# A change to a kernel

A Trainium2 kernel in raw Bass. Each change is traced through the code before it is run; then its result is given, and at the end why.

## The inputs

From the reference program:

~~~python
D_MODEL = 1024
BATCH = 1
SEQ = 512
DEPTH = 2
HG_HEADS = 4
HG_DK = 128
HG_DV = 128
HG_WIDTH = HG_HEADS * HG_DK
HG_CHUNK = 64
AT_HEADS = 8
AT_KV_HEADS = 2
AT_HEAD_DIM = 64
AT_WIDTH = AT_HEADS * AT_HEAD_DIM
AT_KV_WIDTH = AT_KV_HEADS * AT_HEAD_DIM
WINDOW = 128
ATT_BLOCK = 128
N_BRANCH = 2
D_FF = 2816
N_NORMS = 6
EPS = 1e-6
IN_SIZES = (HG_WIDTH, HG_WIDTH, HG_WIDTH, HG_WIDTH,
            AT_WIDTH, AT_KV_WIDTH, AT_KV_WIDTH, D_MODEL, D_MODEL)
D_IN = sum(IN_SIZES)
IN_SPLITS = tuple(int(v) for v in np.cumsum(IN_SIZES)[:-1])
D_BRANCH = 512
D_MIX = 3 * D_BRANCH
A_HEADS = 4
A_QK_DIM = 64
A_V_DIM = 2 * A_QK_DIM
A_QK_COLS = A_HEADS * 2 * A_QK_DIM
A_V_COLS = A_HEADS * A_V_DIM
B_HEADS = 4
B_QK_DIM = 64
B_V_DIM = 128
B_QK_COLS = B_HEADS * B_QK_DIM
B_V_COLS = B_HEADS * B_V_DIM
RET_CHUNK = 128
ROPE_BASE = 10000.0
C_GROUPS = 4
C_GROUP_DIM = D_BRANCH // C_GROUPS
POOL_WINDOWS = (2, 4, 8, 16)
NUM_BUCKETS = 32
MAX_DISTANCE = 128
Q_BLOCK = 128
def setup_inputs(seed=0):
    out = dict(first_inputs(seed))
    for name, value in second_inputs(seed + 1).items():
        if name != "x":
            out[name + "_2"] = value
    return out
def setup_inputs(seed=0):
    import zlib
    import numpy as np
    out = dict(_drawn_inputs(seed))
    spreads = {}
    factors = {'attn_sinks': 2.673, 'diff_subln_w_2': 5.914, 'pool_scale_2': 2.741, 'rel_bias_2': 5.241}
    for name, (base, spread) in spreads.items():
        noise = np.random.default_rng([zlib.crc32(name.encode()), seed]).standard_normal(out[name].shape)
        drawn = base * np.exp(spread * noise) if base else spread * noise
        out[name] = __import__('jax').numpy.asarray(drawn.astype(out[name].dtype))
    for name, factor in factors.items():
        out[name] = (out[name] * factor).astype(out[name].dtype)
    return out
~~~

## The kernel

This version passes the check below. Parts that the changes do not touch are left out, as marked.

~~~python
from contextlib import ExitStack, contextmanager
import numpy as np
import concourse.bass as bass
from concourse import mybir
F32 = mybir.dt.float32
F16 = mybir.dt.float16
I8 = mybir.dt.int8
ALU = mybir.AluOpType
ACT = mybir.ActivationFunctionType
AX = mybir.AxisListType
P = 128
T = 512
D = 1024
KD = D // P
DEPTH = 2
# ... lines 16 to 18 left out
EPS = 1e-6
NB = T // P
# ... lines 21 to 23 left out
WSCALE = 1024.0
ASCALE = 64.0
DS = 1.0 / (WSCALE * ASCALE)
# ... lines 27 to 30 left out
C_NEXT2, C_SUBLN, C_PSCALE, C_LAMI, C_OMLAMI, C_DECAY, C_DL, NP2 = 0, 8, 9, 13, 14, 15, 23, 279
A_HEADS = B_HEADS = 4
POOL_WINDOWS = (2, 4, 8, 16)
PAD = 8
TW = T + 3 * P
MIX_ORDER = [("hf", 0), ("hq", 0), ("hi", 0), ("hf", 1), ("hq", 1), ("hg", 0), ("hi", 1), ("hg", 1), ("ak", 0), ("av", 0)] \
    + [("aq", c) for c in range(4)] + [("gate", n) for n in range(8)]
MIX_COL = dict(hq=0, hf=512, hi=1024, hg=1536, aq=2048, ak=2560, av=2688, gate=2816)
MIX_UNITS = len(MIX_ORDER)
MIX_SLOTS = [()] * 3 + [(0,), (1, 2), (3, 4), (5, 6), (7, 8), (9,), (10,), (11,), (12,), (13,), (14,)] + [(q, q + 1) for q in range(15, 31, 2)]
LAST_SLOTS = range(31, 34)
MIX2_ORDER = [("aq", 0), ("ak", 0), ("av", 0), ("aq", 1), ("ak", 1), ("ag", 0), ("av", 1), ("ag", 1), ("cu", 0), ("cu", 1),
              ("bq", 0), ("bk", 0), ("bg", 0), ("bv", 0), ("bg", 1), ("bv", 1), ("cg", 0), ("cg", 1)]
MIX2_COL = dict(aq=0, ak=512, av=1024, ag=1536, bq=2048, bk=2304, bv=2560, bg=3072, cu=3584, cg=4096)
MIX2_UNITS = len(MIX2_ORDER)
# ... lines 46 to 56 stand in the diff
    def __init__(self, **start):
        self.base, self.n, self.l, self.per, self.j, self.jper = dict(start), {}, 0, {}, 0, {}
    def next(self, name, by=1):
        self.n[name] = self.n.get(name, 0) + by
        return self.now(name)
    def now(self, name):
        v = self.base.get(name, 0) + self.n.get(name, 0)
        if self.per.get(name):
            v = self.l * self.per[name] + v
        if self.jper.get(name):
            v = self.j * self.jper[name] + v
        return v
    def at(self, name, count):
        return self.now(name) - self.n.get(name, 0) + count
    @contextmanager
    def layers(self, reg, per, count=DEPTH):
        for k, v in self.n.items():
            self.base[k] = self.base.get(k, 0) + v
        self.n, self.l, self.per = {}, reg, per
        yield
        bad = {k: v for k, v in self.n.items() if per.get(k) != v}
        assert not bad, f"per layer: {bad}"
        for k, v in per.items():
            self.base[k] = self.base.get(k, 0) + v * count
        self.n, self.l, self.per = {}, 0, {}
    @contextmanager
    def steps(self, reg, count, per):
        start = dict(self.n)
        self.j, self.jper = reg, per
        yield
        for k, v in self.n.items():
            assert v - start.get(k, 0) == per.get(k, 0), (k, v - start.get(k, 0))
            self.n[k] = start.get(k, 0) + count * per.get(k, 0)
        self.j, self.jper = 0, {}
def build_program(nc, a, out):
    with ExitStack() as ctx:
        def sb(name, shape, dt=F32):
            return ctx.enter_context(nc.sbuf_tensor(name, shape, dt))
        def sem(name):
            return ctx.enter_context(nc.semaphore(name))
# ... lines 97 to 100 left out
        ta, tb, tc = sb("ta", [P, 2, T]), sb("tb", [P, 2, T]), sb("tc", [P, 2, T])
        sq = sb("sq", [P, 2, T])
        sqsum = sb("sqsum", [P, T])
        r_post, r_pre, r_tok = sb("r_post", [P, T]), sb("r_pre", [P, T]), sb("r_tok", [P, NB])
# ... lines 105 to 107 left out
        eps = sb("eps", [P, 4])
# ... lines 109 to 111 left out
        g0 = sb("g0", [P, KD])
        small = sb("small", [P, 64])
        pk2, lp2 = sb("pk2", [P, DEPTH, NP2]), sb("lp2", [P, NP2])
        poolw = sb("poolw", [P, 4, P])
        arena = sb("arena", [P, 26048])
        scratch = nc.dram_tensor("rel_scratch", [A_HEADS, 2 * T], F32, kind="Internal").ap()
# ... lines 118 to 126 left out
        hq, hk, hG, hV, hgs = f32(0, 4, T), f32(8, 4, T), f32(16, 4, T), f32(24, NB, T), f32(32, 4, T)
        aq, ak, av = f32(40, 4, T), f32(48, T), f32(50.5, NB, P)
        gates = f32(53, 16, T)
        lev = f32(85, 4, T)
        S = f32(93, NB, T)
# ... lines 132 to 136 left out
        daq, dak, dV, dgs = f32(0, 4, T), f32(8, 4, T), f32(16, NB, T), f32(24, 4, T)
        bq, bk, bV, bgs = f32(32, 2, T), f32(36, 2, T), f32(40, NB, T), f32(48, 4, T)
        cu, cgs = f32(56, 4, T + 2 * PAD), f32(64.25, 4, T)
        toep = f32(72.25, A_HEADS, TW)
        dec, dec2 = f32(86.25, TW), f32(89.75, TW)
        AT = f32(93.25, NB, T)
# ... lines 143 to 148 left out
        lad = [v[:].rearrange("p a b -> p (a b)")[:, 0:T + 2 * PAD] for v in (ta, tb)]
        wsum = f32(24, 4, T)
        pu = [ctx.enter_context(nc.psum_tensor(f"pu{i}", [P, T], F32)) for i in range(4)]
        pm = [ctx.enter_context(nc.psum_tensor(f"pm{i}", [P, T], F32)) for i in range(4)]
# ... lines 153 to 158 left out
        evac = sem("evac")
        y_free = sem("y_free")
        pre_act = sem("pre_act")
        act_done = sem("act_done")
        a_ready = sem("a_ready")
# ... lines 164 to 166 left out
        ss_ready = sem("ss_ready")
        rt_ready = sem("rt_ready")
        x_ready = sem("x_ready")
        hh_ready = sem("hh_ready")
        h_ready = sem("h_ready")
# ... lines 172 to 181 left out
        o_rt = sem("o_rt")
        o_ready = sem("o_ready")
        sc_done = sem("sc_done")
        mx_ready = sem("mx_ready")
        ex_done = sem("ex_done")
        p_ready = sem("p_ready")
        pt_done = sem("pt_done")
# ... lines 189 to 203 left out
        dec_pre = sem("dec_pre")
        dec_done = sem("dec_done")
# ... lines 206 to 216 left out
        def _(sp):
            t = Tally()
            for dst, src in ((cst[:], "cst"), (mask_in, "mask"), (pk1[:], "pk1"), (g0[:], "g0"), (pk2[:], "pk2"),
                             (rel_hot, "rel_hot"), (rel_tab, "rel_bias")):
                sp.dma_start(dst, a[src]).then_inc(consts, 16)
# ... lines 222 to 249 left out
            with sp.Fori(0, DEPTH) as l, t.layers(l, PER1):
                ffn(l, 0)
                for i, (kind, part) in enumerate(MIX_ORDER):
# ... lines 253 to 258 left out
                    else:
                        n = P if kind in ("ak", "av") else 256
                        first = MIX_COL[kind] + part * n
# ... lines 262 to 273 left out
            sp.wait_ge(x_ready, 24 * DEPTH - 8)
# ... lines 275 to 277 left out
            with sp.Fori(0, DEPTH) as l, t.layers(l, PER2):
                for n, (kind, part) in enumerate(MIX2_ORDER):
                    first = MIX2_COL[kind] + part * 256
# ... lines 281 to 298 left out
        def _(pe):
# ... lines 300 to 308 left out
            def unit_ready(banks=True):
                pe.wait_ge(split, t.next("split"))
                if banks:
                    pe.wait_ge(evac, t.next("evac"))
            def pre_norm():
# ... lines 314 to 317 left out
                last.then_inc(ss_ready, 1)
            def post_norm():
                pe.wait_ge(sq_added, t.now("sq_added"))
                nc.tensor.matmul(pm[2][:], ones[:], sqsum[:], start=True, stop=True).then_inc(ss_ready, 1)
            def up_unit(s):
                unit_ready()
                for k in range(KD):
                    pe.wait_ge(h_ready, t.now("h_ready") + k + 1)
# ... lines 326 to 328 left out
            def ffn():
# ... lines 330 to 336 left out
                with pe.Fori(0, KD // 2) as j, t.steps(j, KD // 2, dict(split=4, y_free=2, sq_added=2)):
                    for jj in range(2):
                        pe.wait_ge(y_free, t.next("y_free"))
                        t.next("sq_added")
                        for s in range(2):
                            unit_ready(banks=False)
                            if s:
                                pe.wait_ge(a_ready, t.now("a_ready") + KF)
                            else:
                                pe.wait_ge(a_ready, t.now("a_ready") + HALF_F)
# ... lines 347 to 388 left out
            def attn_scores(n):
# ... lines 390 to 399 left out
                last.then_inc(sc_done, 1)
            def attn_transpose(n):
                pe.wait_ge(p_ready, t.next("p_ready"))
# ... lines 403 to 406 left out
                last.then_inc(pt_done, 1)
# ... lines 408 to 435 left out
            def col_half(s, e, width):
                for k in range(KD):
                    pe.wait_ge(h_ready, t.now("h_ready") + k + 1)
# ... lines 439 to 453 left out
            def mixer():
                for n, (kind, _) in enumerate(MIX_ORDER):
# ... lines 456 to 458 left out
                    if kind in ("hi", "av"):
                        token_unit(s, 256 if kind == "hi" else P).then_inc(unit_done, 1)
# ... lines 461 to 476 left out
                for n in range(4):
                    s = n % 2
                    unit_ready()
                    if n == 0:
                        pe.wait_ge(evac, t.now("evac") + 1)
                    banks = pm if s else pu
# ... lines 483 to 501 left out
            def scores2(i):
# ... lines 503 to 506 left out
                if i % 4 == 3 and i > 3:
                    pe.wait_ge(o_rt, t.next("o_rt"))
# ... lines 509 to 512 left out
                last.then_inc(sc_done, 1)
            def transpose2(i):
                pe.wait_ge(p_ready, t.next("p_ready"))
# ... lines 516 to 519 left out
                last.then_inc(pt_done, 1)
# ... lines 521 to 527 left out
            def retention_scores(hd):
                r, c = slice(64 * (hd % 2), 64 * (hd % 2) + 64), hd // 2
                if hd:
                    pe.wait_ge(o_rt, t.next("o_rt"))
                for b in range(NB):
                    nc.tensor.matmul(pm[b][:], bk[r, c, b * P:(b + 1) * P], bq[r, c], start=True, stop=True).then_inc(ret_done, 1)
            def mixer2_slot(q):
                if q < 16:
                    scores2(q)
                if q in (5, 9, 13, 17):
                    pe.wait_ge(pt_ready, t.next("pt_ready", 4))
                    pe.wait_ge(p_ready, t.now("p_ready"))
                    if q < 17:
                        pe.wait_ge(p_ready, t.now("p_ready") + 1)
# ... lines 542 to 546 left out
                if q == 19:
                    pe.wait_ge(o_rt, t.next("o_rt"))
# ... lines 549 to 560 left out
                if 21 <= q <= 27 and q % 2 == 1:
                    pe.wait_ge(ret_ready, t.next("ret_ready", NB))
                    if q in (21, 25):
                        pe.wait_ge(evac, t.at("evac", 2 + MIX2_ORDER.index(("bv", (q - 21) // 4)) + 1))
                    head_out2(pm[0], bV, (q - 21) // 2)
                if q == 29:
                    pe.wait_ge(o_rt, t.next("o_rt"))
# ... lines 568 to 571 left out
            def mixer2():
                for n, (kind, _) in enumerate(MIX2_ORDER):
# ... lines 574 to 576 left out
                    if kind in ("av", "bv"):
# ... lines 578 to 587 left out
                t.next("h_ready", KD)
                for q in LAST2_SLOTS:
                    mixer2_slot(q)
                for n in range(KD):
                    s = n % 2
                    unit_ready()
                    for k in range(12):
                        if n == 0:
                            pe.wait_ge(m_ready, t.now("m_ready") + k + 1)
                        last = product(pu[2 * s][:], *weights(s, k * P), out2_hi[k], out2_lo[k], k == 0, k == 11)
# ... lines 598 to 606 left out
            pe.wait_ge(rt_ready, PER1["rt_ready"] * DEPTH)
# ... lines 608 to 621 left out
        def _(v):
            t = Tally(unit_done=2)
            V = nc.vector
            v.sem_inc(split, 2)
            v.sem_inc(evac, 2)
            v.sem_inc(y_free, 2)
            v.sem_inc(unit_done, 2)
            v.sem_inc(sq_added, 2)
            v.sem_inc(lev_taken, 2)
# ... lines 631 to 637 stand in the diff
            V.tensor_scalar(pk1[:, :, C_GN1:C_GN3], pk1[:, :, C_GN1:C_GN3], 0.5, None, ALU.mult)
            V.tensor_scalar(pk1[:, :, C_HG:C_HG + 1], pk1[:, :, C_HG:C_HG + 1], ASCALE, None, ALU.mult)
            V.tensor_scalar(g0[:], g0[:], ASCALE, None, ALU.mult)
            V.tensor_scalar(pk2[:, :, 0:C_LAMI], pk2[:, :, 0:C_LAMI], ASCALE, None, ALU.mult)
            V.tensor_copy(mask[:], mask_in)
            v.wait_ge(rel_done, 1)
# ... lines 644 to 650 left out
            V.tensor_tensor(small[:, 8:12], b1, small[:, 0:4], ALU.subtract).then_inc(pre_act, 1)
            v.wait_ge(act_done, t.next("act_done"))
            V.tensor_tensor(small[:, 4:8], small[:, 12:16], small[:, 16:20], ALU.add)
            v.drain()
            V.reciprocal(small[:, 4:8], small[:, 4:8])
# ... lines 656 to 660 left out
            v.drain()
            def lo(s):
                v.wait_ge(hi_split, t.next("hi_split"))
                V.scalar_tensor_tensor(out=w_lo[:, s], in0=stage[:, s], scalar=WSCALE, in1=w_hi[:, s],
                                       op0=ALU.mult, op1=ALU.subtract).then_inc(split, 1)
            def split_h(c, gain):
# ... lines 667 to 681 stand in the diff
                    V.scalar_tensor_tensor(out=x[:, c], in0=ta[:, c % 2], scalar=lp[:, col + c:col + c + 1], in1=x[:, c],
                                           op0=ALU.mult, op1=ALU.add).then_inc(x_ready, 1)
# ... lines 684 to 695 stand in the diff
                V.scalar_tensor_tensor(out=tb[:, s], in0=tc[:, s], scalar=ASCALE, in1=tb[:, s], op0=ALU.mult, op1=ALU.mult)
                v.drain()
                V.tensor_copy(a_hi[:, f], tb[:, s].unsqueeze(1))
                v.drain()
                V.tensor_tensor(a_lo[:, f], tb[:, s].unsqueeze(1), a_hi[:, f], ALU.subtract).then_inc(a_ready, 1)
            def ffn(col, hcol):
                for s in range(2):
                    up_evac(bass.ds(s, 1), s, first=s == 0)
                with v.Fori(0, KF // 2 - 1) as j, t.steps(j, KF // 2 - 1, dict(unit_done=2, hi_split=2, act_done=2)):
                    for s in range(2):
                        up_evac(bass.ds(j * 2 + (2 + s), 1), s)
                with v.Fori(0, KD // 2) as j, t.steps(j, KD // 2, dict(unit_done=4, hi_split=4)):
# ... lines 708 to 723 left out
            def decayed(p):
# ... lines 725 to 727 left out
                q, k = hq[:, hd], hk[:, hd]
# ... lines 729 to 738 left out
            def merge(i):
# ... lines 740 to 742 left out
                V.copy_predicated(S[:, :, 0:P], mask[:, i].unsqueeze(1).to_broadcast([P, NB, P]),
                                  pm[i % 2][:].rearrange("p (b c) -> p b c", b=NB)).then_inc(lev_taken, 1)
            def level(p):
# ... lines 746 to 750 left out
                    if i == 0 and hd:
                        v.wait_ge(o_done, t.next("o_done"))
                    merge(i)
                else:
                    v.wait_ge(off_done, t.next("off_done"))
                if p + 2 < 32:
# ... lines 757 to 764 stand in the diff
                v.drain()
                V.tensor_copy(ohg_hi[hd], tc[:, 0])
                v.drain()
                V.tensor_tensor(ohg_lo[hd], tc[:, 0], ohg_hi[hd], ALU.subtract).then_inc(o_ready, 1)
            def attn_softmax(n):
                w = P if n == 0 else 2 * P
                v.wait_ge(sc_done, t.next("sc_done"))
# ... lines 772 to 781 left out
                V.tensor_tensor(small[:, 16:24], lp[:, C_SINK:C_SINK + 8], small[:, 0:8], ALU.subtract).then_inc(mx_ready, 1)
                v.wait_ge(ex_done, t.next("ex_done"))
                V.tensor_tensor(small[:, 24:32], small[:, 24:32], small[:, 16:24], ALU.add)
                v.drain()
                V.reciprocal(small[:, 24:32], small[:, 24:32])
# ... lines 787 to 789 left out
                last.then_inc(p_ready, 1)
            def attn_low(n):
                v.wait_ge(at_hi, t.next("at_hi"))
                c = slice(n * P, (n + 1) * P)
                V.scalar_tensor_tensor(out=oat_lo[:, :, c], in0=pm[0][:].rearrange("p (c t) -> p c t", c=4), scalar=ASCALE, in1=oat_hi[:, :, c],
                                       op0=ALU.mult, op1=ALU.subtract).then_inc(at_ready, 1)
            def mixer_slot(q):
                hd, step = divmod(q, 5)
                if hd < HG_HEADS:
# ... lines 799 to 801 left out
                    elif step == 3:
# ... lines 803 to 811 left out
                        attn_softmax(n)
                    if step == 2:
                        attn_low(n)
            def mixer():
                pending = False
                for n, (kind, part) in enumerate(MIX_ORDER):
# ... lines 818 to 824 stand in the diff
                    if kind in ("hi", "av"):
# ... lines 826 to 843 stand in the diff
                        for e in range(2):
                            c = 2 * part + e
                            V.tensor_scalar(ta[:, e], tb[:, e], lp[:, C_OMLB + c:C_OMLB + c + 1], lp[:, C_LB + c:C_LB + c + 1], ALU.mult, ALU.add)
                            V.tensor_scalar(hk[:, c], tc[:, e], lp[:, C_OMLB + c:C_OMLB + c + 1], None, ALU.mult)
                        v.drain()
                        V.tensor_scalar(ta[:], ta[:], 2.0 ** -64, None, ALU.max).then_inc(pre_act, 1)
                        v.wait_ge(act_done, t.next("act_done"))
                        for e in range(2):
                            for b in range(NB):
                                V.tensor_tensor_scan(hG[:, 2 * part + e, b * P:(b + 1) * P], ones[:], tb[:, e, b * P:(b + 1) * P], 0.0, ALU.mult, ALU.add)
                        pending = False
                    if n == 2:
                        v.drain()
                        v.wait_ge(s_clear, t.next("s_clear"))
                        exponents(0)
                        exponents(1)
# ... lines 860 to 869 stand in the diff
                    v.wait_ge(unit_done, t.next("unit_done"))
                    for e in range(2):
                        c = 2 * n + e
                        V.scalar_tensor_tensor(out=ta[:, e], in0=banks[2 * e][:], scalar=DS, in1=gates[:, c], op0=ALU.mult, op1=ALU.mult)
                        last = V.scalar_tensor_tensor(out=tb[:, e], in0=banks[2 * e + 1][:], scalar=DS, in1=gates[:, KD + c], op0=ALU.mult, op1=ALU.mult)
                    last.then_inc(evac, 1)
                    v.drain()
                    V.tensor_tensor(tc[:], ta[:], tb[:], ALU.add)
                    v.drain()
                    V.tensor_scalar(mx_hi[:, 2 * n:2 * n + 2], tc[:], ASCALE, None, ALU.mult)
                    v.drain()
                    for e in range(2):
                        V.scalar_tensor_tensor(out=mx_lo[:, 2 * n + e], in0=tc[:, e], scalar=ASCALE, in1=mx_hi[:, 2 * n + e],
# ... lines 883 to 885 left out
                for n in range(4):
                    s = n % 2
                    v.wait_ge(unit_done, t.next("unit_done"))
                    V.tensor_scalar(y[:, 2 * n], pu[2 * s][:], DS, None, ALU.mult)
                    V.tensor_scalar(y[:, 2 * n + 1], pu[2 * s + 1][:], DS, None, ALU.mult).then_inc(evac, 1)
# ... lines 891 to 893 left out
            def layer_scalars():
                z = lp2[:, C_DECAY:C_DECAY + 8]
                lams = lp2[:, C_DL:C_DL + 256].rearrange("p (a b d) -> p a b d", a=2, b=2)
                V.scalar_tensor_tensor(out=small[:, 0:8], in0=z, scalar=-1.0, in1=z, op0=ALU.mult, op1=ALU.min)
                prod = r_post[:, 0:128].rearrange("p (a d) -> p a d", a=2)
                V.tensor_tensor(prod, lams[:, :, 0], lams[:, :, 1], ALU.mult)
                v.drain()
                V.reduce_sum(small[:, 8:10], prod, AX.X).then_inc(pre_act, 1)
                v.wait_ge(act_done, t.next("act_done"))
# ... lines 903 to 905 left out
                V.tensor_scalar(small[:, 24:32], small[:, 16:24], 1.0, None, ALU.subtract).then_inc(pre_act, 1)
                V.tensor_tensor(small[:, 11:12], small[:, 10:11], lp2[:, C_LAMI:C_LAMI + 1], ALU.subtract)
                V.tensor_tensor(small[:, 12:13], lp2[:, C_SUBLN:C_SUBLN + 1], lp2[:, C_OMLAMI:C_OMLAMI + 1], ALU.mult)
# ... lines 909 to 912 left out
                V.reciprocal(small[:, 24:32], small[:, 24:32])
                v.drain()
                v.wait_ge(act_done, t.next("act_done"))
# ... lines 916 to 926 left out
            def decay_exponents(hd):
# ... lines 928 to 932 left out
                V.tensor_tensor(dec, dec, dec2, ALU.add).then_inc(dec_pre, 1)
            def softmax2(i):
                hd, b = divmod(i, NB)
                Lm = tb if i % 2 else ta
                v.drain()
                if i >= 2:
                    v.wait_ge(pt_done, t.next("pt_done"))
                v.wait_ge(sc_done, t.next("sc_done"))
                first = 3 * P - b * P
                for m in range(2):
                    V.tensor_tensor(Lm[:, m], pm[2 * (i % 2) + m][:], toep[:, hd, first:first + T], ALU.add)
# ... lines 944 to 946 left out
                V.tensor_scalar(small[:, 2:4], small[:, 0:2], -1.0, None, ALU.mult).then_inc(mx_ready, 1)
                v.wait_ge(ex_done, t.next("ex_done"))
                V.reciprocal(small[:, 6:8], small[:, 4:6])
# ... lines 950 to 953 left out
                V.scalar_tensor_tensor(out=Lm[:, 0], in0=Lm[:, 1], scalar=small[:, 7:8], in1=Lm[:, 0],
                                       op0=ALU.mult, op1=ALU.add).then_inc(p_ready, 1)
            def split_out2(k):
                v.drain()
                V.tensor_copy(out2_hi[k], r_post[:])
                v.drain()
# ... lines 960 to 967 stand in the diff
                split_out2(k)
            def mixer2_slot(q):
                if q < 16:
                    softmax2(q)
                if q in (7, 11, 15, 19):
                    hd = (q - 7) // 4
                    if q == 19:
                        t.next("pt_done", 2)
                        v.drain().then_inc(rot_ready, 1)
                    head_post2(hd, small[:, 12:13], dgs[:, hd])
                if q == 19:
                    v.wait_ge(rot_done, t.next("rot_done"))
                    cos, sin = cst[:, K_COS:K_COS + T], cst[:, K_SIN:K_SIN + T]
                    for i, z in enumerate((bq[:, 0], bq[:, 1], bk[:, 0], bk[:, 1])):
                        V.tensor_tensor(ta[:, i % 2], z, cos, ALU.mult)
                        V.tensor_tensor(tb[:, i % 2], pm[i][:], sin, ALU.mult)
                        v.drain()
                        last = V.tensor_tensor(z, ta[:, i % 2], tb[:, i % 2], ALU.add)
# ... lines 986 to 988 left out
                if 20 <= q <= 28 and q % 2 == 0:
                    hd = (q - 20) // 2
                    if hd:
                        head_post2(4 + hd - 1, ASCALE, bgs[:, hd - 1])
                    if hd < B_HEADS:
                        v.wait_ge(dec_done, t.next("dec_done"))
                        for b in range(NB):
                            v.wait_ge(ret_done, t.next("ret_done"))
                            first = 3 * P - b * P
                            V.tensor_tensor(AT[:, b], pm[b][:], dec[:, first:first + T], ALU.mult).then_inc(ret_ready, 1)
                        if hd + 1 < B_HEADS:
                            decay_exponents(hd + 1)
                if q == 29:
# ... lines 1002 to 1005 left out
                    for gr in range(4):
                        v.drain()
                        v.wait_ge(pool_done, t.next("pool_done"))
                        V.scalar_tensor_tensor(out=r_post[:], in0=pm[gr][:], scalar=lp2[:, C_PSCALE + gr:C_PSCALE + gr + 1], in1=cgs[:, gr],
                                               op0=ALU.mult, op1=ALU.mult)
                        split_out2(8 + gr)
            def mixer2():
                pending = False
                for n, (kind, part) in enumerate(MIX2_ORDER):
                    s = n % 2
# ... lines 1016 to 1035 stand in the diff
                            if kind == "ak":
                                dst = dak[:, 2 * part + e]
                            elif kind == "bq":
                                dst = bq[:, e]
# ... lines 1040 to 1050 stand in the diff
                    for q in MIX2_SLOTS[n + 1] if n + 1 < MIX2_UNITS else ():
                        mixer2_slot(q)
                v.wait_ge(act_done, t.next("act_done"))
                for q in LAST2_SLOTS:
                    mixer2_slot(q)
                gain = lp2[:, C_NEXT2:C_NEXT2 + KD]
                for c in range(KD):
                    s = c % 2
                    v.wait_ge(unit_done, t.next("unit_done"))
                    V.scalar_tensor_tensor(out=x[:, c], in0=pu[2 * s][:], scalar=DS, in1=x[:, c], op0=ALU.mult, op1=ALU.add).then_inc(evac, 1)
                    v.drain().then_inc(x_ready, 1)
# ... lines 1062 to 1067 left out
            for c in range(KD):
                split_h(c, g0)
# ... lines 1070 to 1072 left out
                v.drain()
                ffn(C_GN1, C_GN2)
                mixer()
                ffn(C_GN5, C_GNEXT)
            with v.Fori(0, DEPTH) as l, t.layers(l, PER2):
                v.drain()
# ... lines 1079 to 1089 stand in the diff
            t = Tally(unit_done=0)
            A = nc.scalar
            def hi(s):
                s_.wait_ge(land[s], t.next(f"land{s}", 32))
                s_.wait_ge(unit_done, t.next("unit_done"))
                A.activation(w_hi[:, s], stage[:, s], ACT.Copy, scale=WSCALE).then_inc(hi_split, 1)
            def act(out_, in_, func, scale=1.0):
                s_.wait_ge(pre_act, t.next("pre_act"))
                A.activation(out_, in_, func, scale=scale).then_inc(act_done, 1)
# ... lines 1099 to 1115 stand in the diff
            def ffn(hcol):
                for s in range(2):
                    if s == 0:
                        pre_root()
                    hi(s)
                    act(tc[:, s], ta[:, s], ACT.Silu)
                with s_.Fori(0, KF // 2 - 1) as j, t.steps(j, KF // 2 - 1, dict(unit_done=2, land0=32, land1=32, pre_act=2)):
                    for s in range(2):
                        hi(s)
                        act(tc[:, s], ta[:, s], ACT.Silu)
                with s_.Fori(0, KD // 2) as j, t.steps(j, KD // 2, dict(unit_done=4, land0=64, land1=64, sq_added=2)):
                    for jj in range(2):
                        hi(0)
                        hi(1)
                        square(jj, pm[jj][:], DS)
                        A.activation(y[:, bass.ds(j * 2 + jj, 1)], pm[jj][:].unsqueeze(1), ACT.Copy, scale=DS).then_inc(y_free, 1)
                residual(lp[:, hcol:hcol + KD])
            def decays(p):
                hd, i = divmod(p, 8)
                s_.wait_ge(lev_pre, t.next("lev_pre"))
                qd, kd = lev[:, 2 * (i % 2)], lev[:, 2 * (i % 2) + 1]
                if i < len(LEVELS):
                    w = qd.rearrange("p (n u l) -> p n u l", u=2, l=LEVELS[i])
                    A.activation(w[:, :, 0], w[:, :, 0], ACT.Exp, scale=-1.0)
                    A.activation(w[:, :, 1], w[:, :, 1], ACT.Exp).then_inc(lev_exp, 1)
                else:
                    gl = hG[:, hd]
                    total = lambda b: gl[:, (b + 1) * P - 1:(b + 1) * P]
                    A.activation(qd[:, P:], gl[:, P:], ACT.Exp)
                    A.activation(qd[:, 0:P], gl[:, 3 * P:], ACT.Exp, bias=total(2))
                    for b in range(3):
                        A.activation(kd[:, b * P:(b + 1) * P], gl[:, b * P:(b + 1) * P], ACT.Exp, bias=total(b), scale=-1.0)
                    A.activation(kd[:, 3 * P:], gl[:, 0:P], ACT.Exp, bias=small[:, 32 + hd:33 + hd], scale=-1.0).then_inc(lev_exp, 1)
            def mixer_slot(q):
                hd, step = divmod(q, 5)
                if step == 0 and 1 <= hd <= HG_HEADS:
                    s_.wait_ge(o_done, t.next("o_done"))
                    A.activation(sq[:, 0], pm[2][:], ACT.Square).then_inc(o_sq, 1)
                if hd < HG_HEADS:
                    for p in ((hd * 8 + 2 * step, hd * 8 + 2 * step + 1) if step < 3 else (hd * 8 + step + 3,)):
                        if step == 4:
                            s_.wait_ge(off_done, t.next("off_done"))
                            A.activation(S[:, 0, P:], pm[2][:, 0:3 * P], ACT.Copy)
                            A.activation(S[:, 1, P:3 * P], pm[3][:, 0:2 * P], ACT.Copy)
                            A.activation(S[:, 2, P:2 * P], pm[3][:, 2 * P:3 * P], ACT.Copy).then_inc(off_taken, 1)
                        if p + 2 < 32:
# ... lines 1162 to 1168 stand in the diff
                    if step == 0:
                        s_.wait_ge(mx_ready, t.next("mx_ready"))
                        for hd in range(AT_HEADS):
                            A.activation(L[:, hd, 0:w], L[:, hd, 0:w], ACT.Exp, bias=small[:, 8 + hd:9 + hd], accum_out=small[:, 24 + hd:25 + hd])
                        A.activation(small[:, 16:24], small[:, 16:24], ACT.Exp).then_inc(ex_done, 1)
                    elif step == 1:
                        s_.wait_ge(pt_done, t.next("pt_done"))
                        for b in range(4):
                            last = A.activation(PT[:, 2 * b:2 * b + 2, 0:w], pm[b][:].rearrange("p (h c) -> p h c", h=2)[:, :, 0:w], ACT.Copy)
                        last.then_inc(pt_ready, 1)
                    else:
                        s_.wait_ge(at_done, t.next("at_done"))
                        A.activation(oat_hi[:, :, n * P:(n + 1) * P], pm[0][:].rearrange("p (c t) -> p c t", c=4), ACT.Copy, scale=ASCALE).then_inc(at_hi, 1)
            def mixer():
                for n, (kind, part) in enumerate(MIX_ORDER):
                    if n == 0:
                        pre_root()
                    hi(n % 2)
                    c = slice(2 * part, 2 * part + 2)
                    if kind == "hf":
                        s_.wait_ge(pre_act, t.next("pre_act"))
# ... lines 1190 to 1201 stand in the diff
                    for q in MIX_SLOTS[n + 1] if n + 1 < MIX_UNITS else ():
# ... lines 1203 to 1208 stand in the diff
                    hi(n % 2)
                    s_.wait_ge(yv, t.next("yv"))
                    for e in range(2):
                        square(e, y[:, 2 * n + e])
                residual(lp[:, C_GN4:C_GN4 + KD])
            def mixer2_slot(q):
                if q in (5, 9, 13, 17) or q in (21, 23, 25, 27):
                    ps = pm[1] if q <= 17 and q % 4 == 1 and q < 20 else pm[0]
                    k = (q - 5) // 4 if q < 20 else NB + (q - 21) // 2
                    if k:
                        s_.wait_ge(m_ready, t.at("m_ready", k))
                    s_.wait_ge(o_done, t.next("o_done"))
                    A.activation(sq[:, 0], ps[:], ACT.Square)
                    A.activation(sq[:, 1], ps[:], ACT.Copy).then_inc(o_sq, 1)
                if 1 <= q <= 16:
                    i = q - 1
                    s_.wait_ge(pt_done, t.next("pt_done"))
                    b = i % NB
# ... lines 1227 to 1233 stand in the diff
                    for m in range(2):
                        last = A.activation(Lm[:, m], Lm[:, m], ACT.Exp, bias=small[:, 2 + m:3 + m], accum_out=small[:, 4 + m:5 + m])
                    s_.drain().then_inc(ex_done, 1)
                if q in (19, 20, 22, 24):
                    s_.wait_ge(dec_pre, t.next("dec_pre"))
                    A.activation(dec, dec, ACT.Exp).then_inc(dec_done, 1)
            def mixer2():
                for n, (kind, part) in enumerate(MIX2_ORDER):
# ... lines 1242 to 1250 stand in the diff
                    for q in MIX2_SLOTS[n + 1] if n + 1 < MIX2_UNITS else ():
                        mixer2_slot(q)
                for q in LAST2_SLOTS:
                    mixer2_slot(q)
                for c in range(KD):
                    hi(c % 2)
                    s_.wait_ge(x_ready, t.next("x_ready"))
                    split_h(c, lp2[:, C_NEXT2:C_NEXT2 + KD])
            s_.wait_ge(init, 1)
            s_.wait_ge(consts, N_CONST)
            hi(0)
            hi(1)
            s_.wait_ge(pre_act, t.next("pre_act"))
            A.activation(small[:, 12:20], small[:, 4:12], ACT.Exp).then_inc(act_done, 1)
            for c in range(KD):
                split_h(c, g0)
            with s_.Fori(0, DEPTH) as l, t.layers(l, PER1):
# ... lines 1268 to 1270 left out
            for hd in range(A_HEADS):
                for e in range(2):
                    w = T if e == 0 else TW - T
                    s_.wait_ge(flip_done, 2 * hd + e + 1)
                    A.activation(toep[:, hd, e * T:e * T + w], pm[(2 * hd + e) % 4][:, 0:w], ACT.Copy).then_inc(flip_copied, 1)
            with s_.Fori(0, DEPTH) as l, t.layers(l, PER2):
# ... lines 1277 to 1279 left out
        def _(g):
# ... lines 1281 to 1295 left out
            def ladder(gr, w):
                src, lo_, hi_ = cu[:, gr], 0, T + 2 * PAD
                k, half = 0, 1
                while True:
# ... lines 1300 to 1303 left out
                    dst = wsum[:, gr] if 2 * half == w else lad[k][:, lo_:hi_]
                    G.tensor_tensor(dst, src[:, lo_ - back:hi_ - back], src[:, lo_ + ahead:hi_ + ahead], ALU.add)
# ... lines 1306 to 1318 left out
            with g.Fori(0, DEPTH) as l, t.layers(l, PER1):
                for phase in range(3):
                    g.wait_ge(ss_ready, t.next("ss_ready"))
# ... lines 1322 to 1325 left out
                    else:
                        with g.Fori(0, KD // 2) as j, t.steps(j, KD // 2, dict(sq_ready=2)):
                            add(0)
                            add(1)
                    g.wait_ge(ss_ready, t.next("ss_ready"))
# ... lines 1331 to 1335 left out
            with g.Fori(0, DEPTH) as l, t.layers(l, PER2):
                g.wait_ge(ss_ready, t.next("ss_ready"))
# ... lines 1338 to 1344 left out
def host_arrays(inp):
# ... lines 1346 to 1355 left out
    o["g0"] = np.ascontiguousarray(g[:, 0, 0])
# ... lines 1357 to 1406 left out
~~~

## The check

Each version is built for the chip and then run in the instruction-level simulator with its race detector on. The run must end, and the outputs must be finite and agree with the reference within bounds. A version can fail by a data race, a semaphore race, a deadlock, NaN or inf, wrong values, a read of memory that it has not written, or a refusal by the build. The simulator fills memory that was never written with NaN and refuses most reads of bytes that still belong to an earlier tile.

## Change 1, to the kernel above

~~~diff
--- before.py
+++ after.py
@@ -46,11 +46,11 @@
 MIX2_SLOTS = [()] * 3 + [(0,)] + [(q, q + 1) for q in range(1, 29, 2)]
 LAST2_SLOTS = range(29, 30)
 PER1 = dict(split=106, land0=32 * 53, land1=32 * 53, hi_split=106, unit_done=106, evac=74, y_free=16, sq_added=48, sq_ready=48,
-            ss_ready=6, rt_ready=6, h_ready=24, hh_ready=24, x_ready=24, a_ready=44, pre_act=60, act_done=60,
+            ss_ready=6, rt_ready=6, h_ready=24, hh_ready=24, x_ready=24, a_ready=44, pre_act=54, act_done=54,
             lev_pre=32, lev_exp=32, lev_done=32, off_done=4, o_done=4, o_ss=4, o_rt=4, sc_done=4, mx_ready=4, ex_done=4, pt_done=4,
             at_done=4, at_hi=4, yv=4, s_clear=1, lev_ready=32, lev_taken=32, off_taken=4, o_sq=4, o_ready=4, at_ready=4, p_ready=4, pt_ready=4, m_ready=8)
 PER2 = dict(split=26, land0=32 * 13, land1=32 * 13, hi_split=26, unit_done=26, evac=26, sq_added=8, sq_ready=8, ss_ready=1, rt_ready=1,
-            h_ready=8, hh_ready=8, x_ready=8, pre_act=8, act_done=8, dec_pre=4, dec_done=4, sc_done=16, mx_ready=16, ex_done=16, p_ready=16, pt_done=16,
+            h_ready=8, hh_ready=8, x_ready=8, pre_act=7, act_done=7, dec_pre=4, dec_done=4, sc_done=16, mx_ready=16, ex_done=16, p_ready=16, pt_done=16,
             pt_ready=16, o_done=8, o_sq=8, o_ss=8, o_rt=8, m_ready=12, rot_ready=2, rot_done=1, ret_done=16, ret_ready=16, pw_land=16,
             pool_sum=1, pool_in=4, pool_done=4, pool_free=1)
 class Tally:
@@ -631,7 +631,6 @@
             V.memset(ones[:], 1.0)
             V.memset(zero[:], 0.0)
             V.memset(eps[:, 0:1], EPS)
-            V.memset(eps[:, 1:2], EPS / DS / DS)
             v.drain().then_inc(init, 1)
             v.wait_ge(consts, N_CONST)
             V.tensor_scalar(pk1[:, :, C_GN2:C_GN1], pk1[:, :, C_GN2:C_GN1], ASCALE, None, ALU.mult)
@@ -667,15 +666,8 @@
                 v.wait_ge(hh_ready, t.next("hh_ready"))
                 V.scalar_tensor_tensor(out=h_lo[:, c], in0=x[:, c], scalar=gain[:, c:c + 1], in1=h_hi[:, c],
                                        op0=ALU.mult, op1=ALU.subtract).then_inc(h_ready, 1)
-            def roots_to_scales():
-                v.wait_ge(rt_ready, t.next("rt_ready"))
-                V.reciprocal(r_pre[:], r_pre[:])
-                V.reciprocal(r_tok[:], r_tok[:])
-                v.drain()
             def residual(col, gain):
                 v.wait_ge(rt_ready, t.next("rt_ready"))
-                V.reciprocal(r_post[:], r_post[:])
-                v.drain()
                 for c in range(KD):
                     V.tensor_tensor(ta[:, c % 2], y[:, c], r_post[:], ALU.mult)
                     v.drain()
@@ -684,12 +676,16 @@
                     if c:
                         split_h(c - 1, gain)
                 split_h(KD - 1, gain)
+            def normed(dst, bank, scale=1.0):
+                return V.scalar_tensor_tensor(out=dst, in0=bank, scalar=DS * scale, in1=r_pre[:], op0=ALU.mult, op1=ALU.mult)
+            def normed_tokens(dst, bank, b):
+                return V.tensor_scalar(dst, bank, r_tok[:, b:b + 1], DS, ALU.mult, ALU.mult)
             def up_evac(f, s, first=False):
                 v.wait_ge(unit_done, t.next("unit_done"))
                 if first:
-                    roots_to_scales()
-                V.tensor_tensor(ta[:, s], pu[2 * s][:], r_pre[:], ALU.mult).then_inc(pre_act, 1)
-                V.tensor_tensor(tb[:, s], pu[2 * s + 1][:], r_pre[:], ALU.mult).then_inc(evac, 1)
+                    v.wait_ge(rt_ready, t.next("rt_ready"))
+                normed(ta[:, s], pu[2 * s][:]).then_inc(pre_act, 1)
+                normed(tb[:, s], pu[2 * s + 1][:]).then_inc(evac, 1)
                 lo(s)
                 v.drain()
                 v.wait_ge(act_done, t.next("act_done"))
@@ -757,8 +753,6 @@
                     exponents(p + 2)
             def head_post(hd):
                 v.wait_ge(o_rt, t.next("o_rt"))
-                V.reciprocal(r_post[:], r_post[:])
-                v.drain()
                 V.scalar_tensor_tensor(out=tc[:, 0], in0=pm[2][:], scalar=lp[:, C_HG:C_HG + 1], in1=r_post[:], op0=ALU.mult, op1=ALU.mult)
                 v.drain()
                 V.tensor_tensor(tc[:, 0], tc[:, 0], hgs[:, hd], ALU.mult)
@@ -818,7 +812,7 @@
                     s = n % 2
                     v.wait_ge(unit_done, t.next("unit_done"))
                     if n == 0:
-                        roots_to_scales()
+                        v.wait_ge(rt_ready, t.next("rt_ready"))
                     if pending:
                         v.wait_ge(act_done, t.next("act_done"))
                         pending = False
@@ -826,18 +820,20 @@
                         w = P if kind == "av" else 256
                         for b in range(NB):
                             dst = av[:, b] if kind == "av" else hV[:, b, part * 256:(part + 1) * 256]
-                            last = V.tensor_scalar(dst, pu[2 * s + b // 2][:, (b % 2) * 256:(b % 2) * 256 + w], r_tok[:, b:b + 1], None, ALU.mult)
+                            last = normed_tokens(dst, pu[2 * s + b // 2][:, (b % 2) * 256:(b % 2) * 256 + w], b)
                         last.then_inc(evac, 1)
                     elif kind == "ak":
-                        V.tensor_tensor(ak, pu[2 * s][:], r_pre[:], ALU.mult).then_inc(evac, 1)
+                        normed(ak, pu[2 * s][:]).then_inc(evac, 1)
                     elif kind == "aq":
-                        V.scalar_tensor_tensor(out=aq[:, part], in0=pu[2 * s][:], scalar=0.125, in1=r_pre[:],
-                                               op0=ALU.mult, op1=ALU.mult).then_inc(evac, 1)
+                        normed(aq[:, part], pu[2 * s][:], 0.125).then_inc(evac, 1)
                     else:
-                        V.tensor_tensor(ta[:, 0], pu[2 * s][:], r_pre[:], ALU.mult)
-                        V.tensor_tensor(ta[:, 1], pu[2 * s + 1][:], r_pre[:], ALU.mult).then_inc(evac, 1)
-                        v.drain().then_inc(pre_act, 1)
-                        pending = True
+                        dst = dict(hf=ta, hq=hq, hg=hgs, gate=gates)[kind]
+                        first = 0 if kind == "hf" else 2 * part
+                        normed(dst[:, first], pu[2 * s][:])
+                        normed(dst[:, first + 1], pu[2 * s + 1][:]).then_inc(evac, 1)
+                        if kind != "gate" or part % 4 == 3:
+                            v.drain().then_inc(pre_act, 1)
+                            pending = kind != "gate"
                     lo(s)
                     if kind == "hf":
                         v.wait_ge(act_done, t.next("act_done"))
@@ -860,10 +856,10 @@
                         decayed(0)
                     for q in MIX_SLOTS[n + 1] if n + 1 < MIX_UNITS else ():
                         mixer_slot(q)
-                v.wait_ge(act_done, t.next("act_done"))
                 t.next("o_done")
                 for q in LAST_SLOTS:
                     mixer_slot(q)
+                v.wait_ge(act_done, t.next("act_done", 2))
                 for n in range(4):
                     s = n % 2
                     banks = pm if s else pu
@@ -960,8 +956,6 @@
                 V.tensor_tensor(out2_lo[k], r_post[:], out2_hi[k], ALU.subtract).then_inc(m_ready, 1)
             def head_post2(k, gain, gate):
                 v.wait_ge(o_rt, t.next("o_rt"))
-                V.reciprocal(r_post[:], r_post[:])
-                v.drain()
                 V.scalar_tensor_tensor(out=r_post[:], in0=sq[:, 1], scalar=gain, in1=r_post[:], op0=ALU.mult, op1=ALU.mult)
                 v.drain()
                 V.tensor_tensor(r_post[:], r_post[:], gate, ALU.mult)
@@ -1016,20 +1010,19 @@
                     banks = pu[2 * s], pu[2 * s + 1]
                     v.wait_ge(unit_done, t.next("unit_done"))
                     if n == 0:
-                        roots_to_scales()
+                        v.wait_ge(rt_ready, t.next("rt_ready"))
                     if pending:
                         v.wait_ge(act_done, t.next("act_done"))
                         pending = False
                     if kind in ("av", "bv"):
                         dst, first = dV if kind == "av" else bV, part * 256
                         for b in range(NB):
-                            last = V.tensor_scalar(dst[:, b, first:first + 256], banks[b // 2][:, (b % 2) * 256:(b % 2) * 256 + 256],
-                                                   r_tok[:, b:b + 1], None, ALU.mult)
+                            last = normed_tokens(dst[:, b, first:first + 256], banks[b // 2][:, (b % 2) * 256:(b % 2) * 256 + 256], b)
                         last.then_inc(evac, 1)
                     elif kind in ("aq", "bk"):
                         for e in range(2):
                             dst = bk[:, e] if kind == "bk" else daq[:, 2 * part + e]
-                            last = V.scalar_tensor_tensor(out=dst, in0=banks[e][:], scalar=0.125, in1=r_pre[:], op0=ALU.mult, op1=ALU.mult)
+                            last = normed(dst, banks[e][:], 0.125)
                         last.then_inc(evac, 1)
                     else:
                         for e in range(2):
@@ -1040,11 +1033,12 @@
                             elif kind == "cu":
                                 dst = cu[:, 2 * part + e, PAD:PAD + T]
                             else:
-                                dst, pending = tc[:, e], True
-                            last = V.tensor_tensor(dst, banks[e][:], r_pre[:], ALU.mult)
+                                dst = dict(ag=dgs, bg=bgs, cg=cgs)[kind][:, 2 * part + e]
+                            last = normed(dst, banks[e][:])
                         last.then_inc(evac, 1)
-                        if pending:
+                        if kind in ("ag", "bg") or (kind, part) == ("cg", 1):
                             v.drain().then_inc(pre_act, 1)
+                            pending = True
                     lo(s)
                     if n == 0:
                         layer_scalars()
@@ -1079,11 +1073,11 @@
                 V.tensor_copy(lp2[:].unsqueeze(1), pk2[:, bass.ds(l, 1)])
                 v.drain()
                 mixer2()
-            roots_to_scales()
-            V.tensor_scalar(r_pre[:], r_pre[:], WSCALE, None, ALU.mult)
+            V.tensor_scalar(g0[:], lp2[:, C_NEXT2:C_NEXT2 + KD], 1.0 / ASCALE, None, ALU.mult)
             v.drain()
+            v.wait_ge(rt_ready, t.next("rt_ready"))
             for c in range(KD):
-                V.scalar_tensor_tensor(out=y[:, c], in0=x[:, c], scalar=lp2[:, C_NEXT2 + c:C_NEXT2 + c + 1], in1=r_pre[:],
+                V.scalar_tensor_tensor(out=y[:, c], in0=x[:, c], scalar=g0[:, c:c + 1], in1=r_pre[:],
                                        op0=ALU.mult, op1=ALU.mult).then_inc(final, 1)
         @block.scalar
         def _(s_):
@@ -1099,17 +1093,20 @@
             def square(c, in_, scale=1.0):
                 s_.wait_ge(sq_added, t.next("sq_added"))
                 A.activation(sq[:, c % 2], in_, ACT.Square, scale=scale).then_inc(sq_ready, 1)
+            def rsqrt(out_, sums, scale):
+                A.activation(out_, sums, ACT.Ln, bias=eps[:, 0:1], scale=scale)
+                s_.drain()
+                return A.activation(out_, out_, ACT.Exp, scale=-0.5)
             def pre_root():
                 s_.wait_ge(ss_ready, t.next("ss_ready"))
-                k = 1.0 / (D * DS * DS)
-                A.activation(r_pre[:], pm[2][:], ACT.Sqrt, bias=eps[:, 1:2], scale=k)
-                A.activation(r_tok[:], pm[3][:, 0:NB], ACT.Sqrt, bias=eps[:, 1:2], scale=k).then_inc(rt_ready, 1)
+                rsqrt(r_pre[:], pm[2][:], 1.0 / D)
+                rsqrt(r_tok[:], pm[3][:, 0:NB], 1.0 / D).then_inc(rt_ready, 1)
             def split_h(c, gain):
                 A.activation(h_hi[:, c], x[:, c], ACT.Copy, scale=gain[:, c:c + 1]).then_inc(hh_ready, 1)
                 square(c, x[:, c])
             def residual(gain):
                 s_.wait_ge(ss_ready, t.next("ss_ready"))
-                A.activation(r_post[:], pm[2][:], ACT.Sqrt, bias=eps[:, 0:1], scale=1.0 / D).then_inc(rt_ready, 1)
+                rsqrt(r_post[:], pm[2][:], 1.0 / D).then_inc(rt_ready, 1)
                 for c in range(KD):
                     s_.wait_ge(x_ready, t.next("x_ready"))
                     split_h(c, gain)
@@ -1162,7 +1159,7 @@
                             decays(p + 2)
                 if step == 1 and 1 <= hd <= HG_HEADS:
                     s_.wait_ge(o_ss, t.next("o_ss"))
-                    A.activation(r_post[:], pm[3][:], ACT.Sqrt, bias=eps[:, 0:1], scale=1.0 / P).then_inc(o_rt, 1)
+                    rsqrt(r_post[:], pm[3][:], 1.0 / P).then_inc(o_rt, 1)
                 if q >= 22:
                     n, step = divmod(q - 22, 3)
                     w = P if n == 0 else 2 * P
@@ -1190,12 +1187,11 @@
                         A.activation(tb[:], ta[:], ACT.Sigmoid)
                         A.activation(tc[:], ta[:], ACT.Sigmoid, scale=-1.0).then_inc(act_done, 1)
                         act(tb[:], ta[:], ACT.Ln)
-                    elif kind == "hq":
-                        act(hq[:, c], ta[:], ACT.Silu)
-                    elif kind == "hg":
-                        act(hgs[:, c], ta[:], ACT.Silu)
-                    elif kind == "gate":
-                        act(gates[:, c], ta[:], ACT.Sigmoid)
+                    elif kind in ("hq", "hg"):
+                        z = dict(hq=hq, hg=hgs)[kind][:, c]
+                        act(z, z, ACT.Silu)
+                    elif kind == "gate" and part == 4:
+                        act(gates[:, 0:KD], gates[:, 0:KD], ACT.Sigmoid)
                     if n == 2:
                         decays(0)
                         decays(1)
@@ -1203,6 +1199,7 @@
                         mixer_slot(q)
                 for q in LAST_SLOTS:
                     mixer_slot(q)
+                act(gates[:, KD:], gates[:, KD:], ACT.Sigmoid)
                 for n in range(4):
                     hi(n % 2)
                 for n in range(4):
@@ -1227,7 +1224,7 @@
                     A.activation(AT[:, :, b * P:(b + 1) * P], pm[2 * (i % 2)][:].rearrange("p (k c) -> p k c", k=NB), ACT.Copy).then_inc(pt_ready, 1)
                 if q in (6, 10, 14, 18) or q in (22, 24, 26, 28):
                     s_.wait_ge(o_ss, t.next("o_ss"))
-                    A.activation(r_post[:], pm[3 if q <= 18 and q % 4 == 2 else 1][:], ACT.Sqrt, bias=eps[:, 0:1], scale=1.0 / P).then_inc(o_rt, 1)
+                    rsqrt(r_post[:], pm[3 if q <= 18 else 1][:], 1.0 / P).then_inc(o_rt, 1)
                 if q < 16:
                     Lm = tb if q % 2 else ta
                     s_.wait_ge(mx_ready, t.next("mx_ready"))
@@ -1242,9 +1239,11 @@
                     if n == 0:
                         pre_root()
                     hi(n % 2)
-                    gate = dict(ag=dgs, bg=bgs, cg=cgs).get(kind)
+                    gate = dict(ag=dgs, bg=bgs).get(kind)
                     if gate is not None:
-                        act(gate[:, 2 * part:2 * part + 2], tc[:], ACT.Silu)
+                        act(gate[:, 2 * part:2 * part + 2], gate[:, 2 * part:2 * part + 2], ACT.Silu)
+                    if (kind, part) == ("cg", 1):
+                        act(cgs, cgs, ACT.Silu)
                     if n == 0:
                         act(small[:, 0:10], small[:, 0:10], ACT.Exp)
                         act(small[:, 16:24], small[:, 16:24], ACT.Ln)
~~~

### Trace

1. The diff, in order.
- PER1 pre_act/act_done go 60 to 54, PER2 8 to 7.
- The memset of `eps[:, 1:2]` is removed.
- `roots_to_scales` and the `r_post` reciprocal go, each with its drain. `normed` and `normed_tokens` are new, and `up_evac` uses `normed`.
- `head_post` loses its reciprocal and drain.
- In V `mixer`, hq, hg and gate are written raw into `hq`, `hgs`, `gates`; pre_act rises only at gate 3 and 7; `act_done` is waited by 2 after LAST_SLOTS.
- `head_post2` loses its reciprocal and drain.
- V `mixer2` writes raw into `dgs`, `bgs`, `cgs`, with one pre_act for both cg units.
- The tail uses `g0`.
- ACT gets `rsqrt` (Ln, drain, Exp), used by `pre_root`, `residual` and the head norms; in-place Silu and Sigmoid follow.

2. Do the layer 1 counts close? Two FFNs give 2 x 22 = 44. In the mixer, each hf raises pre_act twice (the drain, then the `ALU.max` line): 4. hq 2, hg 2, gates at part 3 and part 7: 2. The total is 54. ACT per layer: 44, hf 2 x 2, hq/hg 4, `gate and part == 4` 1, and one act after LAST_SLOTS: 54. V's act_done waits: 44, then 2 inside each hf (4), four pending waits for hq/hg, then `t.next("act_done", 2)`: 54. For hf, `pending` becomes True and the hf branch ends with `pending = False`, so no wait is doubled. hg 1 is unit 7; its pending is taken at ak, unit 8.

3. And layer 2? `layer_scalars` raises pre_act twice and waits twice, matching ACT's Exp and Ln on `small`. ag 2, bg 2, cg 1: 7. V's last wait is the `v.wait_ge(act_done, ...)` after the unit loop, which takes cg's. cg 0 sets no pending, so cg 1 opens without a wait, and ACT's cg 0 issues no act. 7 on each side.

4. Can the moved sigmoids hang? V at gate 3 drains, increments pre_act and goes on. ACT meets its wait only at gate 4, after `hi`, so that increment needs nothing later from ACT. After LAST_SLOTS, ACT waits for gate 7's increment; V gives it before `lo(s)` and before its own LAST_SLOTS. V then waits for both act_done values with all its slots behind it. No cycle appears in the printed lines.

5. Are the raw gates safe against the in-place Sigmoid? Part n fills columns 2n and 2n+1, so parts 0 to 3 fill 0 to 7, which is `gates[:, 0:KD]` with KD = 8. The drain at part 3 covers parts 0 to 2 too. While ACT works on columns 0 to 7, V writes 8 to 15, which are disjoint. The first read by V, `in1=gates[:, c]`, comes after the wait by 2. Column 15 is written at part 7, drained, then transformed by the last act.

6. hq and hgs: V writes columns 2*part and 2*part+1, drains, increments; ACT applies Silu to `[:, c]` of the same slice. `decayed(0)` comes at n = 2, whose head already took hq 0's act_done. `hgs` is read by `head_post` in much later slots for heads 1 to 3, and for head 0 after the pending act_done wait at the head of the unit that follows hg 0.

7. Do the raw writes in mixer2 strike a live alias? `dgs` is f32(24, 4, T), the same place as `wsum`. wsum is written by the pool engine and feeds the pooling whose `pool_done` V awaits at q = 29 for all four groups; the next layer's ag 0 write is later in V's order. head_post2 for head 0 at q = 7 falls after unit 6, whose head waited for ag 0's Silu; head 2 at q = 15 follows ag 1. `bgs` (48 to 56) is first used at q = 22, which follows bg 0 at unit 12. `cgs` (64.25 to 72.25) ends where `toep` starts and is read only at q = 29, after the last act_done. Other arena views stand in left-out lines, but the destinations are unchanged and only move from ACT to the slightly earlier V step of the same unit.

8. `rsqrt`: is the intermediate ordered? Ln writes `out_`, `s_.drain()` follows, Exp rewrites it in place. The Trainium skill, under VectorE, warns that same-engine read after write is unsafe with no wait; the drain supplies it here. For r_pre followed by r_tok, r_tok's own drain comes after r_pre's Exp, and rt_ready rides on r_tok's Exp, so V sees both. The PSUM reads of pm[2] and pm[3] finish before the increment that frees the banks.

9. Can ACT overwrite r_pre while V still reads? The last reads in the mixer are gate 7, drained into a pre_act that ACT awaits. In mixer2 they are cg 1, drained likewise. In an FFN, `up_evac` increments evac on its r_pre read and a_ready later; ACT's next pre_root lies beyond the residual's x_ready increments. r_post: head_post2's use ends with m_ready, and ACT waits `m_ready` k before its next square, so the next rsqrt is later still.

10. Values. Formerly r_pre was 1/sqrt((mean + EPS)/DS^2) = DS/sqrt(mean + EPS). Now it lacks DS, and `normed` multiplies DS back; aq and bk get DS * 0.125; tokens use `r_tok, DS`. Residual and head norms did not carry DS before and do not now. Ln's argument is at least EPS = 1e-6 apart from rounding, so its log is about -13.8 and Exp gives about 1000: finite. The Trainium skill gives ScalarE's Exp error as about 165 ULP, which is small. `eps[:, 0:1]` is memset before `init`; no printed line still reads column 1.

11. The tail: formerly gain * (DS * WSCALE)/sqrt, where DS * WSCALE = 1/ASCALE. Now g0 = gain / ASCALE and r_pre = 1/sqrt: equal. g0's old ACT readers finished with hh_ready, which V awaited at the start. The drain follows the g0 write. The closing pre_root call is in left-out lines; the old tail took one rt_ready also, and the count is the same.

12. Removed drains: does anything lean on them? After a residual, `ta[:, 1]` was read by the c = 7 update of x. split_h(7) waits for hh_ready, which follows that update's x_ready, so the new write of `ta` is ordered. In `head_post` the new first instruction writes `tc[:, 0]`; its readers for the previous head precede later V increments (lev_taken of the next head) on which o_rt depends. `head_post2` reads r_post straight from ACT under o_rt. hf reads of tc end in a drain.

13. Legality: `normed` takes one PSUM tensor and one SBUF tensor with an immediate, within the skill's limit of one PSUM input to VectorE. `normed_tokens` has a pointer scalar and an immediate. `cgs` is handed over as a bare view, as `dec` is. `3 if q <= 18 else 1` picks the same banks for q = 6, 10, 14, 18 and 22 to 28.

14. Nothing found fails. The riskiest new access is V's raw writing of `gates` with a delayed in-place Sigmoid, closed by the drain at part 3 and 7 and by `t.next("act_done", 2)`. The forecast is a pass, with a small doubt left for arena views in unprinted lines.

Verdict before the run: it passes the check (chance of passing: 88 in 100).

### Result

The version passed the check.

## Why change 1 passed

A near version failed with a data race:

~~~text
RaceCondition: Single-core race (core 0)
WRITE(lp2) without proper synchronization with prior op READ(lp2) which is DVE instruction #2240, but this WRITE is only synchronized with DVE instructions through #2239.
[cut]
~~~

From that version to this one:

~~~diff
--- before.py
+++ after.py
@@ -1074,9 +1074,9 @@
                 v.drain()
                 mixer2()
-            V.tensor_scalar(lp2[:, C_NEXT2:C_NEXT2 + KD], lp2[:, C_NEXT2:C_NEXT2 + KD], 1.0 / ASCALE, None, ALU.mult)
+            V.tensor_scalar(g0[:], lp2[:, C_NEXT2:C_NEXT2 + KD], 1.0 / ASCALE, None, ALU.mult)
             v.drain()
             v.wait_ge(rt_ready, t.next("rt_ready"))
             for c in range(KD):
-                V.scalar_tensor_tensor(out=y[:, c], in0=x[:, c], scalar=lp2[:, C_NEXT2 + c:C_NEXT2 + c + 1], in1=r_pre[:],
+                V.scalar_tensor_tensor(out=y[:, c], in0=x[:, c], scalar=g0[:, c:c + 1], in1=r_pre[:],
                                        op0=ALU.mult, op1=ALU.mult).then_inc(final, 1)
         @block.scalar
~~~

The place that could most easily have broken is the scaling of the final gain in the tail. With DS gone from `r_pre`, the gain must be divided by ASCALE. VectorE does this with its first instruction after the layer loop, ahead of any drain.

The near version did it in place on `lp2[:, C_NEXT2:C_NEXT2 + KD]`. The message reports that this WRITE is synchronized with DVE instructions only through #2239, while #2240, also on DVE, still counts as a reader of lp2. It does not name the line of #2240; likely it is the last `h_lo` instruction but one, that of `split_h` for chunk 6, whose gain is `gain = lp2[:, C_NEXT2:C_NEXT2 + KD]`. The `v.drain()` stood after the write, too late to cover that read.

The passing line writes `g0[:]` and only reads lp2. The printed earlier readers of g0 are its opening scaling by ASCALE and the `split_h(c, g0)` calls; drains inside the loops follow VectorE's, and hh_ready covers ScalarE's. The drain after the new write orders it before `scalar=g0[:, c:c + 1]`.

The deciding rule, from the message, is that on VectorE (DVE) a write after a read of the same bytes needs ordering: queue order does not count. The old tail called `roots_to_scales()`, which drained, and wrote r_pre, not lp2.

On a chip. No chip run of this version is shown, and a pass in the simulator leaves that open.

The trace in hindsight. The pass was reached with an incomplete reason. Step 11 covers the deciding line: it checks the values, the drain after the g0 write and g0's ScalarE readers. It does not ask about VectorE reads still in flight, of lp2 or of g0, and step 12's list of removed drains omits the tail's.

No conclusion that the forecast rests on is provably false. Step 1's "pre_act rises only at gate 3 and 7" is true of the gate units alone; hq and hg still raise it, as step 2 counts. Step 6's "much later slots" rests on left-out lines. ScalarE's first head rsqrt is at q = 6, run during hg 0's own unit; it follows the hg 0 Silu on ScalarE with a drain between, so o_rt orders the gate.

The counts 54 and 7 hold on recount. The pass settles, for the checker, the doubt over unprinted arena views.

To carry over. When a change rescales a buffer in place right after a loop, check whether the same engine's last read of it has been drained or waited for; a drain after the write does not order that read.
